# A change to a kernel

A Trainium2 kernel in raw Bass. Each change is traced through the code before it is run; then its result is given, and at the end why.

## The inputs

From the reference program:

~~~python
D_MODEL = 1024
BATCH = 1
SEQ = 512
DEPTH = 1
GRID_W = 64
CTX_LEN = 256
D_CONV = 512
CONV_W = 3
D_RWKV = 512
HEAD_SIZE = 64
N_RWKV_HEADS = D_RWKV // HEAD_SIZE
D_MIX = D_CONV + D_RWKV
D_DECAY_LORA = 64
D_AAA_LORA = 64
D_GATE_LORA = 128
COL_SIZES = (D_CONV, D_CONV, D_CONV, D_RWKV, D_RWKV, D_RWKV, D_GATE_LORA, D_DECAY_LORA, D_DECAY_LORA, D_AAA_LORA, D_AAA_LORA)
COL_SPLITS = (512, 1024, 1536, 2048, 2560, 3072, 3200, 3264, 3328, 3392)
D_IN_PROJ = 3 * D_CONV + 3 * D_RWKV + D_GATE_LORA + 2 * D_DECAY_LORA + 2 * D_AAA_LORA
N_KEYS = 128
N_EXPERTS = N_KEYS * N_KEYS
PEER_HEADS = 8
PEER_TOPK = 16
D_QUERY = 256
D_HALF = D_QUERY // 2
PEER_CHUNK = 128
NORM_EPS = 1e-6
LNX_EPS = 64e-5
kernel_name = 'hybrid_conv_rwkv7_peer_dit_layer'
_drawn_inputs = setup_inputs
def setup_inputs(seed: int = 0) -> dict:
    key = jax.random.key(seed)
    ks = jax.random.split(key, 25)
    L, D = DEPTH, D_MODEL
    def nrm(k, shape, s):
        return jax.random.normal(k, shape, jnp.float32) * s
    return {
        'x': nrm(ks[0], (BATCH, SEQ, D), 1.0),
        'c': nrm(ks[1], (BATCH, D), 1.0),
        'ctx': nrm(ks[2], (BATCH, CTX_LEN, D), 1.0),
        'c_ctx': nrm(ks[3], (D,), 1.0),
        'w_mod': nrm(ks[4], (L, D, 6 * D), 0.5 * D ** -0.5),
        'b_mod': nrm(ks[5], (L, 6 * D), 0.01),
        'norm_gains': 1.0 + nrm(ks[6], (L, 4, D), 0.05),
        'w_in': nrm(ks[7], (L, D, D_IN_PROJ), D ** -0.5),
        'w_out': nrm(ks[8], (L, D_MIX, D), D_MIX ** -0.5),
        'conv_w': nrm(ks[9], (L, CONV_W, D_CONV), CONV_W ** -0.5),
        'tshift_mu': jax.random.uniform(ks[10], (L, 2, 3, D_RWKV), jnp.float32, 0.0, 0.5),
        'decay_w0': jax.random.uniform(ks[11], (L, 2, D_RWKV), jnp.float32, -6.0, 0.0),
        'decay_w2': nrm(ks[12], (L, 2, D_DECAY_LORA, D_RWKV), 0.5 * D_DECAY_LORA ** -0.5),
        'iclr_a0': nrm(ks[13], (L, 2, D_RWKV), 0.5),
        'iclr_a2': nrm(ks[14], (L, 2, D_AAA_LORA, D_RWKV), 0.5 * D_AAA_LORA ** -0.5),
        'gate_w2': nrm(ks[15], (L, D_GATE_LORA, D_RWKV), D_GATE_LORA ** -0.5),
        'k_k': 0.85 + nrm(ks[16], (L, D_RWKV), 0.05),
        'k_a': 1.0 + nrm(ks[17], (L, D_RWKV), 0.05),
        'r_k': nrm(ks[18], (L, N_RWKV_HEADS, HEAD_SIZE), 0.1),
        'lnx_g': 1.0 + nrm(ks[19], (L, D_RWKV), 0.05),
        'lnx_b': nrm(ks[20], (L, D_RWKV), 0.01),
        'peer_wq': nrm(ks[21], (L, D, PEER_HEADS * D_QUERY), D ** -0.5),
        'peer_subkeys': nrm(ks[22], (L, PEER_HEADS, 2, N_KEYS, D_HALF), D_HALF ** -0.5),
        'peer_u': nrm(ks[23], (L, N_EXPERTS, D), D ** -0.5),
        'peer_v': nrm(ks[24], (L, N_EXPERTS, D), D ** -0.5),
    }
def setup_inputs(seed=0):
    import zlib
    import numpy as np
    out = dict(_drawn_inputs(seed))
    spreads = {}
    factors = {'lnx_b': 5.396}
    for name, (base, spread) in spreads.items():
        noise = np.random.default_rng([zlib.crc32(name.encode()), seed]).standard_normal(out[name].shape)
        drawn = base * np.exp(spread * noise) if base else spread * noise
        out[name] = __import__('jax').numpy.asarray(drawn.astype(out[name].dtype))
    for name, factor in factors.items():
        out[name] = (out[name] * factor).astype(out[name].dtype)
    return out
~~~

## The kernel

This version passes the check below. Parts that the changes do not touch are left out, as marked.

~~~python
import concourse.bass as bass
from concourse import mybir
from contextlib import ExitStack
F32 = mybir.dt.float32
U32 = mybir.dt.uint32
ALU = mybir.AluOpType
ACT = mybir.ActivationFunctionType
AX = mybir.AxisListType
P = 128
D = 1024
KT = D // P
T = 512
TC = 256
TT = T + TC
NT = T // P
NTC = TC // P
GRID = 64
DH = 64
PAIRS = 4
C = 64
NCH = TT // C
NXC = T // C
NB = 4
MOD_SLABS = [(0, 256), (256, 512), (768, 512), (1280, 512), (1792, 256)]
NORM_EPS = 1e-6
LNX_EPS = 64e-5
DECAY = 0.6065306597126334
HEADS = 8
# ... lines 29 to 35 stand in the diff
 CV0, CV1, CV2) = range(18)
NPAR = 18
(C0_R, C0_K, C0_V, OMKA) = range(18, 22)
NPP = 22
LINKS = 14
SUB = 16
TRI = DH // SUB * (SUB * DH + SUB)
RING = 8
def layer(nc, x, c, ctx_in, c_ctx, w_mod, b_mod, norm_gains, w_in, w_out, conv_w, tshift_mu,
          decay_w0, decay_w2, iclr_a0, iclr_a2, gate_w2, k_k, k_a, r_k, lnx_g, lnx_b,
          peer_wq, peer_subkeys, peer_u, peer_v, out):
    with ExitStack() as stack:
        _layer(nc, stack, x, c, ctx_in, c_ctx, w_mod, b_mod, norm_gains, w_in, w_out, conv_w, tshift_mu,
               decay_w0, decay_w2, iclr_a0, iclr_a2, gate_w2, k_k, k_a, r_k, lnx_g, lnx_b,
               peer_wq, peer_subkeys, peer_u, peer_v, out)
def _layer(nc, stack, x, c, ctx_in, c_ctx, w_mod, b_mod, norm_gains, w_in, w_out, conv_w, tshift_mu,
           decay_w0, decay_w2, iclr_a0, iclr_a2, gate_w2, k_k, k_a, r_k, lnx_g, lnx_b,
           peer_wq, peer_subkeys, peer_u, peer_v, out):
    ARENA = 53120
    MOD = ARENA - 2048 - 7 * D
    arena = stack.enter_context(nc.sbuf_tensor("arena", [P, ARENA], F32))
    psum_all = stack.enter_context(nc.psum_tensor("banks", [P, 8 * 512], F32))
    psum = [psum_all[:, 512 * i:512 * i + 512] for i in range(8)]
    class Cut:
        def __init__(self, at, end=ARENA):
            self.at, self.end = at, end
        def __call__(self, *shape):
            n = 1
            for s in shape:
                n *= s
            a = arena[:, self.at:self.at + n]
            self.at += n
            assert self.at <= self.end, (self.at, self.end)
            if len(shape) == 2:
                a = a.rearrange("p (a b) -> p a b", b=shape[1])
            elif len(shape) == 3:
                a = a.rearrange("p (a b c) -> p a b c", b=shape[1], c=shape[2])
            elif len(shape) == 4:
                a = a.rearrange("p (a b c d) -> p a b c d", b=shape[1], c=shape[2], d=shape[3])
            return a
    def sem(name):
        return stack.enter_context(nc.semaphore(name))
# ... lines 78 to 90 left out
    pc_all = keep(2 * PAIRS, NCH)
# ... lines 92 to 119 left out
    k_sh = cut(TT)
    v_sh = cut(TT)
    r_sh = cut(T)
    kk = cut(TT)
# ... lines 124 to 131 left out
    e1 = cut(TT)
    e2 = cut(TT)
    e3 = cut(TT)
    t1 = cut(TT)
    t2 = cut(TT)
    rk = cut(T)
    PP_AT = cut.at
    pp = cut(NPP)
    scan_keep = cut(TT)
    conv_in = [t1[:, 0:T], e1[:, 0:T]]
# ... lines 142 to 147 left out
    BKb = cut(2, NCH, P)
    KRb = cut(2, NCH, P)
    VSb = cut(NCH, P)
    CO, XO = 1, TC + 3
# ... lines 152 to 180 left out
    LE, LO, SV, IK = [LE0, LE1, LE2, LE3], [LO0, LO1, LO2, LO3], [SV0, SV1, SV2, SV3], [IK0, IK1, IK2, IK3]
# ... lines 182 to 197 left out
    rows = cut(4, D)
    g1row, sh2row, a2row, g2row = (rows[:, i, :] for i in range(4))
    all_rows = rows.rearrange("p a b -> p (a b)")
# ... lines 201 to 253 left out
    posf = table_bank[:, 32:48]
    expert_f32 = table_bank[:, 48:64]
    cand_number = table_bank[:, 64:128]
    v16 = [v16a, v16b]
    def v3(a):
        return a.rearrange("p (i c) -> p i c", c=P)
    def heads3(a):
        return a[:, 0:NB * DH].rearrange("p (i c) -> p i c", c=DH)
    bk_dram = nc.dram_tensor("bk_scratch", [2 * PAIRS, P, NCH * P], F32, kind="Internal").ap()
    kr_dram = nc.dram_tensor("kr_scratch", [2 * PAIRS, P, NCH * P], F32, kind="Internal").ap()
    vs_dram = nc.dram_tensor("vs_scratch", [PAIRS, P, NCH * P], F32, kind="Internal").ap()
    tri_dram = nc.dram_tensor("tri_scratch", [2 * 2 * NB * TRI], F32, kind="Internal").ap()
    inv_dram = nc.dram_tensor("inv_scratch", [2, 2 * NB * 8, SUB * SUB], F32, kind="Internal").ap()
    cond_loaded = sem("cond_then_subkeys_loaded")
    param_rows_loaded = sem("param_rows_loaded")
    latents_loaded = [sem(f"latents_loaded{i}") for i in range(NT)]
    context_loaded = [sem(f"context_loaded{i}") for i in range(NTC)]
    wmod_loaded = [sem(f"wmod_loaded{i}") for i in range(len(MOD_SLABS))]
    constants_made = sem("constants_made")
    silu_made = sem("silu_made")
    params_transposed = sem("params_transposed")
    param_columns_made = sem("param_columns_made")
    mod_products = sem("mod_products")
    mod_rows_moved = sem("mod_rows_moved")
    mod_columns_made = sem("mod_columns_made")
    square_sums = sem("square_sums")
    roots_made = sem("roots_made")
    vector_steps = sem("vector_steps")
    normed_rows = sem("normed_rows")
    rows_transposed = sem("rows_transposed")
    hT_latent = sem("hT_latent_columns")
    hT_context = sem("hT_context_columns")
    win_loaded = [sem(f"win_loaded{i}") for i in range(3)]
    projections_made = sem("projections_made")
    projections_evacuated = sem("projections_evacuated")
    lora_loaded = sem("lora_loaded")
    aux_products = sem("aux_products")
    aux_evacuated = sem("aux_evacuated")
    shifted = sem("shifted")
    kk_ready = sem("kk_ready")
    decay_sums = sem("decay_sums")
# ... lines 295 to 300 stand in the diff
    bonus_product_in = sem("bonus_product_in")
    conv_steps = sem("conv_steps")
    bonus_made = sem("bonus_made")
    stage3_vector_done = sem("stage3_vector_done")
    masks_made = sem("masks_made")
    front_loaded = [sem(f"front_loaded{d}") for d in range(2)]
    values_loaded = [sem(f"values_loaded{d}") for d in range(2)]
    reads_loaded = [sem(f"reads_loaded{d}") for d in range(2)]
    identities_placed = sem("identities_placed")
    front_products = [sem(f"front_products{d}") for d in range(2)]
    front_scalar = [sem(f"front_scalar_moves{d}") for d in range(2)]
    front_vector = [sem(f"front_vector_moves{d}") for d in range(2)]
    back_products = [sem(f"back_products{d}") for d in range(2)]
    back_scalar = [sem(f"back_scalar_moves{d}") for d in range(2)]
    back_vector = [sem(f"back_vector_moves{d}") for d in range(2)]
    triangles_saved = sem("triangles_saved")
    triangles_loaded = sem("triangles_loaded")
    base_steps = sem("base_inverse_steps")
    inverses_saved = sem("inverses_saved")
    base_loaded = sem("base_loaded")
    base_spread = sem("base_spread")
    state_read = sem("state_read")
    state_read_split = sem("state_read_split")
    y_from_state = sem("y_from_state")
    chunk_applied = sem("chunk_applied")
    state_written = sem("state_written")
    y_from_chunk = sem("y_from_chunk")
    y_summed = sem("y_summed")
    rows_loaded = sem("rows_loaded")
    bias_rows_loaded = sem("bias_rows_loaded")
    wout_loaded = [sem(f"wout_half_loaded{i}") for i in range(2)]
    row_weights_loaded = [wmod_loaded[0], sem("row_weights_loaded")]
    ROW_LOADS_BEFORE = [16, 0]
    silu_spread = sem("silu_spread")
    modulation_rows = sem("modulation_rows")
    modulation_rows_moved = sem("modulation_rows_moved")
    rows_finished = sem("rows_finished")
    head_norm_vector = sem("head_norm_vector")
    head_norm_scalar = sem("head_norm_scalar")
    y_transposed = sem("y_transposed")
    y_moved = sem("y_moved")
# ... lines 342 to 393 left out
    ITEMS = [[0, 1, 2, 3], [3, 2, 1, 0]]
# ... lines 395 to 403 left out
    def bcast(m, rows, cols):
        w = cols.stop - cols.start
        return m[rows, cols].unsqueeze(1).broadcast_to([rows.stop - rows.start, NB, w])
# ... lines 407 to 410 left out
    LOW, HIGH, ALL = slice(0, DH), slice(DH, P), slice(0, P)
# ... lines 412 to 417 left out
    def head_rows(g):
        if g < 3:
            return ysum[:, g], ysum[:, 3]
        x = [slice(0, 2), slice(2, NXC)][g - 3]
# ... lines 422 to 456 left out
    def move_tiles(p, tiles, src):
        dst = ysum[:, p].rearrange("p a b -> p (a b)").rearrange("p (t c k) -> p t c k", c=2, k=DH)
        src = src.rearrange("p (t h k) -> p t h k", h=2, k=DH)
        for c, rows in ((0, LOW), (1, HIGH)):
            for out_rows, h in ((LOW, 1), (HIGH, 0)):
                i = nc.scalar.activation(dst[out_rows, tiles, c, :], src[rows, :, h, :], ACT.Identity)
# ... lines 463 to 473 left out
    def sync4(sp, conv_load):
        def own_slice(m, d):
            b = m % 3
            return slice(ORDER[d][b] * NB * P, (ORDER[d][b] + 1) * NB * P)
        def front_loads(m):
            p = m // 3
            for d in range(2):
# ... lines 481 to 486 left out
                sp.dma_start(KRs[:, d].rearrange("p a b -> p (a b)"), kr_dram[2 * p + d][:, src]).then_inc(front_loaded[d], 16)
# ... lines 488 to 492 left out
        def read_loads(m):
# ... lines 494 to 496 left out
            for d in range(2):
                src = own_slice(m, d)
                sp.dma_start(LE[m % 4][LOW, d, :], kr_dram[2 * p + d][LOW, src]).then_inc(reads_loaded[d], 16)
                sp.dma_start(LO[m % 4][HIGH, d, :], kr_dram[2 * p + d][HIGH, src]).then_inc(reads_loaded[d], 16)
        def triangles_out(m, d):
# ... lines 502 to 508 left out
            dst = tri_dram.rearrange("(d i h e) -> d h i e", d=2, h=2, e=TRI)[d][:, :, 0:DH * DH].rearrange("h i (r c) -> h r i c", c=DH)
            sp.dma_start(dst[0], tri[LOW, d]).then_inc(triangles_saved, 16)
            sp.dma_start(dst[1], tri[HIGH, d]).then_inc(triangles_saved, 16)
# ... lines 512 to 554 left out
        sp.wait_ge(spilled_done, 16 * 5 * PAIRS)
# ... lines 556 to 579 left out
    def pool_masks(pool):
# ... lines 581 to 593 left out
        for d in range(2):
            sg_ = 1 - 2 * d
            for tile, ops in ((msk_e, (ALU.is_gt, ALU.is_ge)), (msk_o, (ALU.is_ge, ALU.is_gt))):
                for h in range(2):
                    for rows in (LOW, HIGH):
                        a = tile[rows, d, DH * h:DH * h + DH]
# ... lines 600 to 618 left out
        for d in range(2):
            for l in range(2):
                put(nc.gpsimd.tensor_copy(lvl[HIGH, d, l, 0:DH], lvl[HIGH, d, l, DH:P]))
        put(nc.gpsimd.tensor_copy(own_block[HIGH, 0:DH], own_block[HIGH, DH:P]))
# ... lines 623 to 625 left out
    def pool4(pool):
        pool.wait_ge(pair_dir_ready, 2 * PAIRS)
        pool.wait_ge(aux_products, 7 * PAIRS)
        pool.wait_ge(spilled_done, 16 * 5 * PAIRS)
        placed = [0]
        def identities(k):
            for rows in (LOW, HIGH):
                placed[0] += 1
                nc.gpsimd.tensor_copy(IK[k][rows, :, :, rows], ident[rows, rows].unsqueeze(1).unsqueeze(1).broadcast_to(
                    [DH, 2, NB, DH])).then_inc(identities_placed, 1)
                pool.wait_ge(identities_placed, placed[0])
        S = slice(0, 8 * 2 * NB)
# ... lines 638 to 664 left out
        def spread(n):
# ... lines 666 to 668 left out
            own = own_block[:, 0:DH].rearrange("p (a b) -> p a b", b=SUB).unsqueeze(1).broadcast_to([P, NB, DH // SUB, SUB])
            for w, dst in enumerate((ZZ, XX)):
                for d in range(2):
# ... lines 672 to 675 left out
                    nc.gpsimd.tensor_tensor(dst[:, d].rearrange("p i (a b) -> p i a b", b=SUB), src, own, ALU.mult).then_inc(base_spread, 1)
# ... lines 677 to 697 left out
    def scalar4(act, conv_copy):
        def copies(mm, i, which):
# ... lines 700 to 710 left out
            for d in range(2):
                xc = NB * ORDER[d][cb] + ITEMS[d][i] - TC // C
                src = [C1, C2][which][:, P * d:P * d + P]
                nc.scalar.activation(Yb[HIGH, xc, d, which, :], src[HIGH, 0:DH], ACT.Identity)
                last = nc.scalar.activation(Yb[LOW, xc, d, which, :], src[LOW, DH:P], ACT.Identity)
            last.then_inc([y_from_state, y_from_chunk][which], 1)
        def pair_moved(p):
            act.wait_ge(y_transposed, p + 1)
            for h in range(2):
                move_tiles(p, slice(2 * h, 2 * h + 2), W2[0][:, 2 * P * h:2 * P * h + 2 * P]).then_inc(y_moved, 1)
# ... lines 721 to 726 left out
        def turned_keys(m, d):
# ... lines 728 to 733 left out
            for rows, other in ((LOW, HIGH), (HIGH, LOW)):
                nc.scalar.activation(BQ[m % 3][rows, d, :, rows], src[rows, :, rows], ACT.Identity)
                last = nc.scalar.activation(IK[m % 4][rows, d, :, other], src[rows, :, other], ACT.Identity)
# ... lines 737 to 804 left out
    def vector4(dve, conv_rows):
# ... lines 806 to 813 left out
        def advance(mm, i):
# ... lines 815 to 819 left out
            for d in range(2):
                c = NB * ORDER[d][cb] + ITEMS[d][i]
                dst = v3(SV[nb % 4][:, d])[:, ITEMS[d][ni]]
                if ni == 0:
                    dve.wait_ge(front_scalar[d], NFS * nb + FS["v"])
                for rows in (LOW, HIGH):
                    last = nc.vector.tensor_scalar(dst[rows, rows], C2[rows, P * d + rows.start:P * d + rows.stop],
                                                   pc_all[rows, 2 * cp + d, c:c + 1], None, ALU.mult)
            last.then_inc(state_written, 1)
        def even_products(m, d):
# ... lines 830 to 839 left out
            nc.vector.tensor_tensor(NBD[LOW, d], g[LOW, :, 0:DH], bcast(msk_e[:, d], LOW, slice(0, DH)), ALU.mult)
            nc.vector.tensor_tensor(BQ[m % 3][LOW, d, :, DH:P], g[LOW, :, DH:P], bcast(msk_e[:, d], LOW, slice(DH, P)), ALU.mult)
            nc.vector.tensor_tensor(v3(LE[m % 4][:, d])[HIGH], g[HIGH], bcast(msk_e[:, d], HIGH, ALL), ALU.mult).then_inc(front_vector[d], 1)
        def odd_products(m, d):
            g = v3(W1[d][:, :])
            dve.wait_ge(front_products[d], NFP * m + FP["g"])
            nc.vector.tensor_tensor(NBD[HIGH, d], g[HIGH, :, DH:P], bcast(msk_o[:, d], HIGH, slice(DH, P)), ALU.mult)
            nc.vector.tensor_tensor(BQ[m % 3][HIGH, d, :, 0:DH], g[HIGH, :, 0:DH], bcast(msk_o[:, d], HIGH, slice(0, DH)), ALU.mult)
            nc.vector.tensor_tensor(v3(LO[m % 4][:, d])[LOW], g[LOW], bcast(msk_o[:, d], LOW, ALL), ALU.mult).then_inc(front_vector[d], 1)
        def corrections(m, level):
            for d in range(2):
                dve.wait_ge(back_products[d], NBP * m + BP[["a0", "t0"][level]])
                nc.vector.tensor_tensor(AA[:, d], heads3(B[d]), bcast(lvl[:, d, level], ALL, LOW), ALU.mult).then_inc(back_vector[d], 1)
        def add_product(m, dst, step):
            for d in range(2):
                dve.wait_ge(back_products[d], NBP * m + BP[step])
                nc.vector.tensor_tensor(dst[:, d], heads3(B[d]), dst[:, d], ALU.add).then_inc(back_vector[d], 1)
        def gate_pair(p):
            dve.wait_ge(y_moved, 2 * p + 2)
            dve.wait_ge(bonus_shifted, 1)
            gate_tiles(dve, p, slice(0, T), 2 * p)
# ... lines 861 to 911 left out
    def tensor4(pe, conv_product):
# ... lines 913 to 932 left out
        def apply_chunk(mm, i):
# ... lines 934 to 948 left out
            for d in range(2):
                ci = ITEMS[d][i]
                m = nc.tensor.matmul(C2[:, P * d:P * d + P], v3(QQ[mm % 2][:, d])[:, ci], RB[:, d], start=True, stop=last)
                if not last:
                    for cols in (LOW, HIGH):
# ... lines 954 to 967 left out
        def by_head(dst, left, right):
            for rows in (LOW, HIGH):
                m = nc.tensor.matmul(dst(rows), left(rows), right(rows), start=True, stop=True)
            return m
        def head_products(bank, left, right, s):
            four(lambda i: by_head(lambda rows: bank[rows, DH * i:DH * i + DH], lambda rows: left[rows, i], lambda rows: right[rows, i]), s)
        def head_turns(bank, left, s):
            four(lambda i: by_head(lambda rows: bank[rows, DH * i:DH * i + DH], lambda rows: left[rows, i],
                                   lambda rows: ident[rows, rows]), s)
        def products(m, d):
# ... lines 978 to 981 left out
            def even_and_odd(i):
                nc.tensor.matmul(W2[d][:, P * i:P * i + P], keys[LOW, d, i], KRs[LOW, d, i], start=True, stop=True)
                return nc.tensor.matmul(W1[d][:, P * i:P * i + P], keys[HIGH, d, i], KRs[HIGH, d, i], start=True, stop=True)
# ... lines 985 to 995 left out
        def do(m, nxt, chain):
# ... lines 997 to 1036 left out
            for d in range(2):
                pe.wait_ge(back_vector[d], NBV * m + BV["x1"])
                pe.wait_ge(front_scalar[d], NFS * m + FS["bk"])
                four(lambda i: by_head(lambda rows: B[d][rows, P * i:P * i + P], lambda rows: XX[rows, d, i],
                                       lambda rows: BQ[m % 3][rows, d, i]), back_products[d])
# ... lines 1042 to 1091 left out
    def sync5(sp):
# ... lines 1093 to 1096 left out
        def row(dst, src):
            sp.dma_start(dst, src.unsqueeze(0).broadcast_to([P, D])).then_inc(rows_loaded, 16)
# ... lines 1099 to 1170 left out
    def move_columns(act, t):
        for h in range(2):
            act.wait_ge(h2_transposed, 2 * t + h + 1)
            dst = h2T[:, 4 * h:4 * h + 4, P * t - P:P * t] if t else h2T0[:, 4 * h:4 * h + 4]
            nc.scalar.activation(dst, v3(psum[h][:, :]), ACT.Identity).then_inc(h2_columns, 1)
# ... lines 1176 to 1197 left out
    def scalar5(act):
# ... lines 1199 to 1214 left out
        move_tiles(PAIRS - 1, slice(0, 1), psum[4][:, 0:P]).then_inc(y_moved, 1)
# ... lines 1216 to 1228 left out
        move_tiles(PAIRS - 1, slice(1, NT), psum[1][:, 0:3 * P]).then_inc(y_moved, 1)
# ... lines 1230 to 1249 left out
    def vector5(dve):
# ... lines 1251 to 1260 left out
        gate_tiles(dve, PAIRS - 1, slice(0, P), 2 * PAIRS - 2)
# ... lines 1262 to 1378 left out
    def pool6(pool):
        def gather(kind, g, hi, j, first):
            ring, table, sems, used = [(u_ring, peer_u[0], u_rows, dots), (v_ring, peer_v[0], v_rows, experts_added)][kind]
            if not (first and hi == 0 and j < RING):
                pool.wait_ge(used, NSL * g + j + 1 - RING)
            pool.indirect_dma_start(ring[:, j % RING, :], None, table,
                                    bass.IndirectOffsetOnAxis(ap=idx[:, hi % 4, j:j + 1].bitcast(U32), axis=0)
# ... lines 1386 to 1520 left out
    def vector6(dve):
# ... lines 1522 to 1658 left out
        gate_tiles(dve, PAIRS - 1, slice(P, T), 2 * PAIRS)
# ... lines 1660 to 1705 left out
        def finish_last():
# ... lines 1707 to 1711 left out
            for h in range(2):
                cols = slice(512 * h, 512 * h + 512)
# ... lines 1714 to 1866 left out
        pair_loads(PAIRS - 1, False, True)
        def conv_load(q, j):
            sp.wait_ge(projections_made, 3 * (q + PAIRS) + j + 1)
            at = ((4, 8, 0)[j] + q) * P
            sp.dma_start(wring[:, j], win_v[:, :, at:at + P]).then_inc(win_loaded[j], 16)
        for q in range(2):
            for j in range(3):
                conv_load(q, j)
        sync4(sp, conv_load)
        for stage in later_stages["sync"]:
            stage(sp)
    @block.gpsimd
    def _(pool):
        n = [0]
        def put(i, done=constants_made):
            n[0] += 1
            i.then_inc(done, 1)
            pool.wait_ge(done, n[0])
        put(nc.gpsimd.memset(ident, 0.0))
        put(nc.gpsimd.memset(head_ones, 0.0))
        put(nc.gpsimd.memset(eps[:, 0:1], NORM_EPS))
        put(nc.gpsimd.memset(eps[:, 1:2], 1e-12))
        put(nc.gpsimd.memset(eps[:, 2:3], LNX_EPS))
        put(nc.gpsimd.memset(eps[:, 3:4], 0.0))
        put(nc.gpsimd.memset(par[:, PAIRS], 0.0))
        put(nc.gpsimd.affine_select(out=ident, in_=ident, compare_op=ALU.not_equal, fill=1.0, base=0,
                                    pattern=[[-1, P]], channel_multiplier=1))
        put(nc.gpsimd.memset(head_ones[0:DH, 0:DH], 1.0))
        put(nc.gpsimd.memset(head_ones[DH:P, DH:P], 1.0))
        assert pool_masks(pool) == n_masks
        pool.wait_ge(hT_latent, KT)
        pool.wait_ge(hT_context, KT)
        n[0] = 0
        pool.wait_ge(silu_made, 2)
        for tile in (lora, kraw, vraw, rraw, VSb, KRb):
            put(nc.gpsimd.memset(tile, 0.0), pads_zeroed)
        nc.gpsimd.tensor_copy(silb, silu_col[:, :, 0:1].broadcast_to([P, KT, DT])).then_inc(silu_spread, 1)
        nc.gpsimd.memset(row_pick, 0.0).then_inc(silu_spread, 1)
        pool.wait_ge(silu_spread, 2)
        for g in range(P // DT):
            nc.gpsimd.memset(row_pick[DT * g:DT * g + 1, :], 1.0).then_inc(silu_spread, 1)
# ... lines 1908 to 1925 stand in the diff
    def _(act):
        act.wait_ge(cond_loaded, 32)
        nc.scalar.activation(ccs, cc, ACT.Sigmoid).then_inc(silu_made, 1)
        act.wait_ge(constants_made, 6)
        def move_mod_rows(i):
            at, w = MOD_SLABS[i]
            act.wait_ge(mod_products, i + 1)
            nc.scalar.activation(modrow[0:2, at:at + w], MOD_ROWS[i], ACT.Identity).then_inc(mod_rows_moved, 1)
        for i in range(NTC + NT):
            if i == NTC:
                move_mod_rows(0)
                move_mod_rows(1)
            elif i == NTC + 2:
                move_mod_rows(2)
            if i < NTC:
                act.wait_ge(context_loaded[i], 16)
                src = ctxn[:, i, :]
            else:
                act.wait_ge(latents_loaded[i - NTC], 16)
                src = xn[:, i - NTC, :]
            nc.scalar.activation(sq, src, ACT.Square, accum_out=ssq[:, i:i + 1]).then_inc(square_sums, 1)
            act.wait_ge(square_sums, i + 1)
            nc.scalar.activation(rstd[:, i:i + 1], ssq[:, i:i + 1], ACT.Sqrt, bias=eps[:, 0:1],
                                 scale=1.0 / D).then_inc(roots_made, 1)
        move_mod_rows(3)
        move_mod_rows(4)
        act.wait_ge(mod_columns_made, 3)
        for k in range(KT):
            act.wait_ge(rows_transposed, [2, 2, 2, 2, 4, 5, 7, 8][k])
            nc.scalar.activation(hT[:, k, TC:TT], psum[LATENT_BANKS[k]][:, 0:T], ACT.Identity, bias=shsc[:, k, 0:1],
                                 scale=tab[:, k, 0:1]).then_inc(hT_latent, 1)
        act.wait_ge(projections_made, 1)
        nc.scalar.activation(lo_w[:, TC:TT], psum[0][:, 0:T], ACT.Tanh)
        nc.scalar.activation(lo_w[:, 0:TC], psum[1][:, 0:TC], ACT.Tanh).then_inc(projections_evacuated, 1)
        act.wait_ge(projections_made, 2)
        nc.scalar.activation(lo_a[:, TC:TT], psum[2][:, 0:T], ACT.Identity)
        nc.scalar.activation(lo_a[:, 0:TC], psum[3][:, 0:TC], ACT.Identity).then_inc(projections_evacuated, 1)
        act.wait_ge(projections_made, 3)
        nc.scalar.activation(lo_g, psum[4][:, 0:T], ACT.Sigmoid).then_inc(projections_evacuated, 1)
        def move_parts(p, e):
            act.wait_ge(modulation_rows, 4 * p + 2 * e + 1)
            nc.scalar.activation(row_parts, psum[7][:, 0:T], ACT.Identity).then_inc(modulation_rows_moved, 1)
        def move_row(s):
            act.wait_ge(modulation_rows, 2 * s + 2)
            nc.scalar.activation(all_rows[:, bass.ds(s * T, T)], psum[7][:, 0:T], ACT.Identity).then_inc(modulation_rows_moved, 1)
        def pair(p, first):
            def aux(d, which):
                act.wait_ge(aux_products, 7 * p + [[1, 3], [2, 4]][d][which])
                if which == 0 and (d or not first):
                    act.wait_ge(decay_sums, 2 * p + d)
                if which == 1 and not first:
                    act.wait_ge(pair_dir_ready, 2 * p - 1 + d)
                dst, col = [decay_sig, aa[:, d]][which], 2 * which + d
                bx, bc = LOW_RANK_BANKS[d][which]
                nc.scalar.activation(dst[:, TC:TT], psum[bx][:, 0:T], ACT.Sigmoid, bias=bias4[:, col:col + 1])
                nc.scalar.activation(dst[:, 0:TC], psum[bc][:, 0:TC], ACT.Sigmoid,
                                     bias=bias4[:, col:col + 1]).then_inc(aux_evacuated, 1)
            def factors(d):
# ... lines 1984 to 1989 stand in the diff
            act.wait_ge(projections_made, 3 * p + 4)
            if first:
                act.wait_ge(pads_zeroed, 8)
            else:
                act.wait_ge(shifted, 3 * p)
            nc.scalar.activation(kraw[:, XO:XO + T], psum[0][:, 0:T], ACT.Identity)
            nc.scalar.activation(kraw[:, CO:CO + TC], psum[1][:, 0:TC], ACT.Identity).then_inc(projections_evacuated, 1)
            act.wait_ge(pair_biases, p + 1)
            aux(0, 0)
            act.wait_ge(projections_made, 3 * p + 5)
            nc.scalar.activation(rraw[:, 1:1 + T], psum[2][:, 0:T], ACT.Identity).then_inc(projections_evacuated, 1)
            if not first:
                move_row(2 * p - 1)
            aux(1, 0)
            aux(0, 1)
            aux(1, 1)
            act.wait_ge(shifted, 3 * p + 1)
            nc.scalar.activation(sqk, k_sh, ACT.Square, scale=pp[:, K_K:K_K + 1]).then_inc(kk_ready, 1)
            move_parts(p, 0)
            act.wait_ge(projections_made, 3 * p + 6)
            nc.scalar.activation(vraw[:, XO:XO + T], psum[3][:, 0:T], ACT.Identity)
            nc.scalar.activation(vraw[:, CO:CO + TC], psum[4][:, 0:TC], ACT.Identity).then_inc(projections_evacuated, 1)
            act.wait_ge(aux_products, 7 * p + 5)
            nc.scalar.activation(t2[:, TC:TT], psum[5][:, 0:T], ACT.Sqrt, bias=eps[:, 1:2])
            nc.scalar.activation(t2[:, 0:TC], psum[6][:, 0:TC], ACT.Sqrt, bias=eps[:, 1:2]).then_inc(aux_evacuated, 1)
            move_row(2 * p)
            factors(0)
            move_parts(p, 1)
            act.wait_ge(shifted, 3 * p + 3)
            if not first:
                act.wait_ge(spilled_done, 16 * 5 * p)
            v_c = v_sh.rearrange("p (n c) -> p n c", c=C)
            nc.scalar.activation(VSb[0:DH, :, DH:P], v_c[0:DH], ACT.Identity).then_inc(vs_ready, 1)
            nc.scalar.activation(VSb[DH:P, :, 0:DH], v_c[DH:P], ACT.Identity).then_inc(vs_ready, 1)
            act.wait_ge(aux_products, 7 * p + 6)
            nc.scalar.activation(gate[:, p, :], psum[2][:, 0:T], ACT.Identity).then_inc(aux_evacuated, 1)
            factors(1)
        pair(0, True)
        with act.Fori(1, PAIRS) as p:
            pair(p, False)
        act.wait_ge(pair_dir_ready, 2 * PAIRS)
        credit(act, conv_steps, 8)
        def conv_copy(q):
            act.wait_ge(projections_made, 3 * q + 3 * PAIRS + 4)
            act.wait_ge(conv_steps, 4 * q + 4)
            nc.scalar.activation(conv_in[q % 2], psum[CONV_BANKS[q][0]][:, 0:T], ACT.Identity).then_inc(projections_evacuated, 1)
        conv_copy(0)
        move_row(2 * PAIRS - 1)
        conv_copy(1)
        scalar4(act, conv_copy)
        for stage in later_stages["scalar"]:
            stage(act)
    @block.vector
    def _(dve):
        n_dv = [0]
        dve.wait_ge(silu_made, 1)
        nc.vector.tensor_tensor(silu_col.rearrange("p k v -> p v k"), cc, ccs, ALU.mult).then_inc(silu_made, 1)
        def normed(t):
            src = ctxn[:, t, :] if t < NTC else xn[:, t - NTC, :]
            dve.wait_ge(roots_made, t + 1)
            nc.vector.reciprocal(rstd[:, t:t + 1], rstd[:, t:t + 1]).then_inc(normed_rows, 1)
            dve.wait_ge(normed_rows, 2 * t + 1)
            nc.vector.tensor_scalar(xs[:, t, :], src, rstd[:, t:t + 1], None, ALU.mult).then_inc(normed_rows, 1)
        for t in range(NTC):
            normed(t)
        dve.wait_ge(params_transposed, 1)
        nc.vector.tensor_copy(pcolA[:, 0:24], psum[1][:, 0:24]).then_inc(param_columns_made, 1)
        dve.wait_ge(params_transposed, 2)
        nc.vector.tensor_copy(par[:, 0:PAIRS].rearrange("p r i -> p i r"),
                              psum[7][:, 0:4 * NPAR].rearrange("p (i r) -> p i r", r=PAIRS)).then_inc(param_columns_made, 1)
        dve.wait_ge(constants_made, 10)
        nc.vector.tensor_copy(mix_diag, head_ones).then_inc(param_columns_made, 1)
        for t in range(NTC, NTC + NT):
            normed(t)
        dve.wait_ge(mod_products, len(MOD_SLABS) + 1)
        dve.wait_ge(param_columns_made, 3)
        nc.vector.tensor_tensor(shsc, psum[0][:, 0:32].rearrange("p (a b) -> p a b", b=2),
                                pcolA[:, 0:16].unsqueeze(2).broadcast_to([P, 16, 2]), ALU.add).then_inc(mod_columns_made, 1)
        dve.wait_ge(mod_columns_made, 1)
        nc.vector.tensor_scalar(tab, shsc[:, 8:16], 1.0, None, ALU.add).then_inc(mod_columns_made, 1)
        dve.wait_ge(mod_columns_made, 2)
        nc.vector.tensor_tensor(tab, tab, pcolA[:, 16:24].unsqueeze(2).broadcast_to([P, 8, 2]),
                                ALU.mult).then_inc(mod_columns_made, 1)
        dve.wait_ge(mod_columns_made, 3)
        for k in range(KT):
            dve.wait_ge(rows_transposed, [1, 1, 1, 1, 3, 3, 6, 6][k])
            nc.vector.tensor_scalar(hT[:, k, 0:TC], psum[CONTEXT_BANKS[k // 2]][:, TC * (k % 2):TC * (k % 2) + TC],
# ... lines 2077 to 2079 left out
        def chunks(a):
            return a.rearrange("p (n c) -> p n c", c=C)
        def pair(p, first):
            n_dv[0] = 0
            base = p * PAIR_STEPS
            def link(ins):
                n_dv[0] += 1
                ins.then_inc(vector_steps, 1)
                dve.wait_ge(vector_steps, base + n_dv[0])
            def shift(raw, off, cols, dst, dst0, c0, mp, mn):
                o = dst[:, dst0:dst0 + cols]
                link(nc.vector.tensor_scalar(o, raw[:, off:off + cols], pp[:, c0:c0 + 1], None, ALU.mult))
                link(nc.vector.scalar_tensor_tensor(o, raw[:, off - 1:off - 1 + cols], pp[:, mp:mp + 1], o, ALU.mult, ALU.add))
                return nc.vector.scalar_tensor_tensor(o, raw[:, off + 1:off + 1 + cols], pp[:, mn:mn + 1], o, ALU.mult, ALU.add)
            if not first:
                dve.wait_ge(aux_evacuated, 6 * p)
            nc.vector.tensor_copy(pp[:, 0:NPAR], par[:, p, :]).then_inc(pair_params, 1)
            dve.wait_ge(pair_params, 6 * p + 1)
            nc.vector.tensor_scalar(pp[:, C0_R:C0_R + 3], pp[:, MP_R:MP_R + 3], -1.0, 1.0, ALU.mult, ALU.add).then_inc(pair_params, 1)
            nc.vector.tensor_scalar(pp[:, OMKA:OMKA + 1], pp[:, K_A:K_A + 1], -1.0, 1.0, ALU.mult, ALU.add).then_inc(pair_params, 1)
            dve.wait_ge(pair_params, 6 * p + 3)
            nc.vector.tensor_tensor(pp[:, C0_R:C0_R + 3], pp[:, C0_R:C0_R + 3], pp[:, MN_R:MN_R + 3], ALU.subtract).then_inc(pair_params, 3)
            dve.wait_ge(pair_params, 6 * p + 6)
            dve.wait_ge(projections_evacuated, 3 * p + 4)
            link(shift(kraw, CO, TC, k_sh, 0, C0_K, MP_K, MN_K))
            shift(kraw, XO, T, k_sh, TC, C0_K, MP_K, MN_K).then_inc(shifted, 1)
            def cumulate(d):
                dve.wait_ge(aux_evacuated, 6 * p + 1 + d)
                if d or not first:
                    dve.wait_ge(decay_factors, 2 * p + d)
                link(nc.vector.tensor_tensor_scan(cs, scan_keep, decay_sig, 0.0, ALU.mult, ALU.add))
                if d == 0:
                    link(nc.vector.tensor_copy(cum_with, cs))
                    nc.vector.tensor_tensor(cum_before, cs, decay_sig, ALU.subtract).then_inc(decay_sums, 1)
                else:
                    tot = chunks(cs)[:, :, C - 1:C].broadcast_to([P, NCH, C])
                    link(nc.vector.tensor_tensor(chunks(cum_before), tot, chunks(cs), ALU.subtract))
                    nc.vector.tensor_tensor(cum_with, cum_before, decay_sig, ALU.add).then_inc(decay_sums, 1)
            def products(d):
                dve.wait_ge(decay_factors, 2 * p + d + 1)
                dve.wait_ge(aux_evacuated, 6 * p + 3 + d)
                if not first:
                    dve.wait_ge(spilled_done, 16 * 5 * p)
# ... lines 2123 to 2143 stand in the diff
            dve.wait_ge(projections_evacuated, 3 * p + 6)
            if not first:
                dve.wait_ge(vs_ready, 2 * p)
            link(shift(vraw, CO, TC, v_sh, 0, C0_V, MP_V, MN_V))
# ... lines 2148 to 2154 stand in the diff
            nc.vector.tensor_tensor(bonus[:, p, :], psum[7][:, 0:T], v_sh[:, TC:TT], ALU.mult).then_inc(bonus_made, 1)
            cumulate(1)
            dve.wait_ge(aux_evacuated, 6 * p + 4)
            nc.vector.tensor_copy(bias4, par[:, p + 1, W0_F:W0_F + 4]).then_inc(pair_biases, 1)
            products(1)
            return n_dv[0]
        n = pair(0, True)
        assert n == PAIR_STEPS, n
        with dve.Fori(1, PAIRS) as p:
            pair(p, False)
        def rows_of(a):
            return a.rearrange("p (n c) -> p n c", c=GRID)
        def conv_rows(q):
            banks = CONV_BANKS[q]
            nc.vector.tensor_copy(pp[:, 0:NPAR], par[:, q, :]).then_inc(pair_params, 1)
            dve.wait_ge(pair_params, q + 6 * PAIRS + 1)
            dve.wait_ge(projections_evacuated, q + 3 * PAIRS + 4)
            dve.wait_ge(projections_made, 3 * q + 3 * PAIRS + 5)
            nc.vector.tensor_tensor(t2[:, 0:T], conv_in[q % 2], psum[banks[1]][:, 0:T], ALU.mult).then_inc(conv_steps, 1)
            dve.wait_ge(conv_steps, 4 * q + 9)
            nc.vector.tensor_scalar(cs[:, 0:T], t2[:, 0:T], pp[:, CV1:CV1 + 1], None, ALU.mult).then_inc(conv_steps, 1)
            dve.wait_ge(conv_steps, 4 * q + 10)
            z, o = rows_of(t2[:, 0:T]), rows_of(cs[:, 0:T])
            nc.vector.scalar_tensor_tensor(o[:, :, 1:], z[:, :, :-1], pp[:, CV0:CV0 + 1], o[:, :, 1:],
                                           ALU.mult, ALU.add).then_inc(conv_steps, 1)
            dve.wait_ge(conv_steps, 4 * q + 11)
            nc.vector.scalar_tensor_tensor(o[:, :, :-1], z[:, :, 1:], pp[:, CV2:CV2 + 1], o[:, :, :-1],
                                           ALU.mult, ALU.add).then_inc(conv_steps, 1)
            dve.wait_ge(conv_steps, 4 * q + 12)
            dve.wait_ge(projections_made, 3 * q + 3 * PAIRS + 6)
            nc.vector.tensor_tensor(yconv[:, q, :], psum[banks[2]][:, 0:T], cs[:, 0:T], ALU.mult).then_inc(stage3_vector_done, 1)
        for q in range(2):
            conv_rows(q)
        vector4(dve, conv_rows)
        for stage in later_stages["vector"]:
            stage(dve)
    @block.tensor
    def _(pe):
        pe.wait_ge(constants_made, 8)
        pe.wait_ge(silu_made, 2)
        def mod_rows(i):
# ... lines 2196 to 2206 left out
        def turn_context(k):
            for t in range(NTC):
                at = TC * (k % 2) + P * t
# ... lines 2210 to 2246 left out
        def project(j, bx, bc, loads):
            pe.wait_ge(win_loaded[j], loads)
            for k in range(KT):
                m = nc.tensor.matmul(psum[bx][:, 0:T], wring[:, j, k, :], hT[:, k, TC:TT], start=k == 0, stop=k == KT - 1)
                if bc is not None:
                    m = nc.tensor.matmul(psum[bc][:, 0:TC], wring[:, j, k, :], hT[:, k, 0:TC], start=k == 0, stop=k == KT - 1)
            m.then_inc(projections_made, 1)
        pe.wait_ge(win_loaded[0], 16)
        for k in range(KT):
            pe.wait_ge(hT_latent, k + 1)
            nc.tensor.matmul(psum[0][:, 0:T], wring[:, 0, k, :], hT[:, k, TC:TT], start=k == 0, stop=k == KT - 1)
            pe.wait_ge(hT_context, k + 1)
            m = nc.tensor.matmul(psum[1][:, 0:TC], wring[:, 0, k, :], hT[:, k, 0:TC], start=k == 0, stop=k == KT - 1)
# ... lines 2260 to 2264 left out
        def low_rank(which):
            src = [lo_w, lo_a][which]
            for d, rows in enumerate((LOW, HIGH)):
                nc.tensor.matmul(psum[LOW_RANK_BANKS[d][which][0]][:, 0:T], lora[rows, d, which, :], src[rows, TC:TT], start=True, stop=True)
            for d, rows in enumerate((LOW, HIGH)):
                nc.tensor.matmul(psum[LOW_RANK_BANKS[d][which][1]][:, 0:TC], lora[rows, d, which, :], src[rows, 0:TC], start=True,
# ... lines 2271 to 2286 left out
        def pair(p, first):
# ... lines 2288 to 2310 left out
            nc.tensor.matmul(psum[5][:, 0:T], head_ones, sqk[:, TC:TT], start=True, stop=True)
            nc.tensor.matmul(psum[6][:, 0:TC], head_ones, sqk[:, 0:TC], start=True, stop=True).then_inc(aux_products, 1)
# ... lines 2313 to 2324 left out
        def conv_product(q, j, half=None):
# ... lines 2326 to 2333 left out
            for k in range(KT) if half is None else range(4 * half, 4 * half + 4):
                m = nc.tensor.matmul(psum[CONV_BANKS[q][j]][:, 0:T], wring[:, j, k, :], hT[:, k, TC:TT], start=k == 0, stop=k == KT - 1)
# ... lines 2336 to 2373 left out
~~~

## The check

Each version is built for the chip and then run in the instruction-level simulator with its race detector on. The run must end, and the outputs must be finite and agree with the reference within bounds. A version can fail by a data race, a semaphore race, a deadlock, NaN or inf, wrong values, a read of memory that it has not written, or a refusal by the build. The simulator fills memory that was never written with NaN and refuses most reads of bytes that still belong to an earlier tile.

## Change 1, to the kernel above

~~~diff
--- before.py
+++ after.py
@@ -29,7 +29,7 @@
 KEYS = 128
 TOPK = 16
 ROWS = [(0, 1, 16), (1, 1, 8), (2, 1, 5), (3, 1, 4), (4, 1, 3), (5, 3, 2), (8, 8, 1)]
-PAIR_STEPS = 40
+PAIR_STEPS = 31
 DT = 32
 NCAND = sum(m * w for _, m, w in ROWS)
 (MP_R, MP_K, MP_V, MN_R, MN_K, MN_V, W0_F, W0_B, A0_F, A0_B, K_K, K_A, R_K, LNX_G, LNX_B,
@@ -295,6 +295,8 @@
     decay_factors = sem("decay_factors")
     pair_dir_ready = sem("pair_dir_ready")
     vs_ready = sem("vs_ready")
+    keys_normed = sem("keys_normed")
+    reads_scaled = sem("reads_scaled")
     spilled_done = sem("spilled")
     pads_zeroed = sem("pads_zeroed")
     pair_params, pair_biases = sem("pair_params"), sem("pair_biases")
@@ -1908,18 +1910,35 @@
             pool.wait_ge(silu_spread, 3 + g)
         put(nc.gpsimd.memset(scan_keep, 1.0), pads_zeroed)
         put(nc.gpsimd.memset(scan_keep.rearrange("p (n c) -> p n c", c=C)[:, :, 0:1], 0.0), pads_zeroed)
-        def spills(p):
+        def scale_reads(p, d, first):
+            def chunks(a):
+                return a.rearrange("p (n c) -> p n c", c=C)
+            pool.wait_ge(decay_factors, 2 * p + d + 1)
+            pool.wait_ge(keys_normed, p + 1)
+            pool.wait_ge(shifted, 3 * p + 2)
+            if not first:
+                pool.wait_ge(spilled_done, 16 * 5 * p)
+            f1, f2, kk3, r3 = chunks(e1), chunks(e2), chunks(kk), chunks(r_sh)
+            later = slice(TC // C, NCH)
+            k = [0]
+            for rows, own, other in ((LOW, LOW, HIGH), (HIGH, HIGH, LOW)):
+                for dst, a, f in ((KRb[rows, d, :, own], kk3[rows], f1[rows]), (KRb[rows, d, later, other], r3[rows], f2[rows, later])):
+                    k[0] += 1
+                    nc.gpsimd.tensor_tensor(dst, a, f, ALU.mult).then_inc(reads_scaled, 1)
+                    pool.wait_ge(reads_scaled, 8 * p + 4 * d + k[0])
+        def spills(p, first):
             pool.wait_ge(vs_ready, 2 * p + 2)
             apart(pool)
             pool.dma_start(vs_dram[p], VSb.rearrange("p a b -> p (a b)")).then_inc(spilled_done, 16)
             for d in range(2):
+                scale_reads(p, d, first)
+                pool.dma_start(kr_dram[2 * p + d], KRb[:, d].rearrange("p a b -> p (a b)")).then_inc(spilled_done, 16)
                 pool.wait_ge(pair_dir_ready, 2 * p + d + 1)
                 apart(pool)
                 pool.dma_start(bk_dram[2 * p + d], BKb[:, d].rearrange("p a b -> p (a b)")).then_inc(spilled_done, 16)
-                pool.dma_start(kr_dram[2 * p + d], KRb[:, d].rearrange("p a b -> p (a b)")).then_inc(spilled_done, 16)
-        spills(0)
+        spills(0, True)
         with pool.Fori(1, PAIRS) as p:
-            spills(p)
+            spills(p, False)
         for stage in later_stages["pool"]:
             stage(pool)
     @block.scalar
@@ -1984,6 +2003,7 @@
                 act.wait_ge(decay_sums, 2 * p + d + 1)
                 if d or not first:
                     act.wait_ge(pair_dir_ready, 2 * p + d)
+                    act.wait_ge(reads_scaled, 8 * p + 4 * d)
                 nc.scalar.activation(e1, cum_before, ACT.Exp, scale=-DECAY)
                 nc.scalar.activation(e3, cum_with, ACT.Exp, scale=DECAY)
                 nc.scalar.activation(e2, cum_with, ACT.Exp, scale=-DECAY).then_inc(decay_factors, 1)
@@ -2123,21 +2143,19 @@
                 link(nc.vector.tensor_scalar(t1, aa[:, d], pp[:, K_A:K_A + 1], pp[:, OMKA:OMKA + 1], ALU.mult, ALU.add))
                 link(nc.vector.tensor_tensor(t1, t1, k_sh, ALU.mult))
                 k3 = chunks(t1)
-                f1, f2, f3, kk3, r3 = chunks(e1), chunks(e2), chunks(e3), chunks(kk), chunks(r_sh)
+                f2, f3 = chunks(e2), chunks(e3)
                 lo, hi = slice(0, DH), slice(DH, P)
                 link(nc.vector.tensor_tensor(BKb[lo, d, :, DH:P], k3[lo], f3[lo], ALU.mult))
                 link(nc.vector.tensor_tensor(BKb[hi, d, :, 0:DH], k3[hi], f3[hi], ALU.mult))
                 link(nc.vector.scalar_tensor_tensor(t1, kk, -1.0, aa[:, d], ALU.mult, ALU.mult))
                 link(nc.vector.tensor_tensor(BKb[lo, d, :, 0:DH], k3[lo], f3[lo], ALU.mult))
                 link(nc.vector.tensor_tensor(BKb[hi, d, :, DH:P], k3[hi], f3[hi], ALU.mult))
-                link(nc.vector.tensor_tensor(KRb[lo, d, :, 0:DH], kk3[lo], f1[lo], ALU.mult))
-                link(nc.vector.tensor_tensor(KRb[hi, d, :, DH:P], kk3[hi], f1[hi], ALU.mult))
-                link(nc.vector.tensor_tensor(KRb[lo, d, TC // C:, DH:P], r3[lo], f2[lo, TC // C:], ALU.mult))
-                link(nc.vector.tensor_tensor(KRb[hi, d, TC // C:, 0:DH], r3[hi], f2[hi, TC // C:], ALU.mult))
                 at = C - 1 if d == 0 else 0
                 nc.vector.tensor_copy(pc_all[:, p * 2 + d, :], f2[:, :, at]).then_inc(pair_dir_ready, 1)
             cumulate(0)
             dve.wait_ge(projections_evacuated, 3 * p + 5)
+            if not first:
+                dve.wait_ge(reads_scaled, 8 * p)
             shift(rraw, 1, T, r_sh, 0, C0_R, MP_R, MN_R).then_inc(shifted, 1)
             dve.wait_ge(shifted, 3 * p + 2)
             nc.vector.scalar_tensor_tensor(rk, r_sh, pp[:, R_K:R_K + 1], k_sh[:, TC:TT], ALU.mult, ALU.mult).then_inc(bonus_product_in, 1)
@@ -2148,7 +2166,10 @@
             shift(vraw, XO, T, v_sh, TC, C0_V, MP_V, MN_V).then_inc(shifted, 1)
             dve.wait_ge(aux_evacuated, 6 * p + 5)
             link(nc.vector.reciprocal(t2, t2))
-            link(nc.vector.scalar_tensor_tensor(kk, k_sh, pp[:, K_K:K_K + 1], t2, ALU.mult, ALU.mult))
+            if not first:
+                dve.wait_ge(reads_scaled, 8 * p)
+            nc.vector.scalar_tensor_tensor(kk, k_sh, pp[:, K_K:K_K + 1], t2, ALU.mult, ALU.mult).then_inc(keys_normed, 1)
+            dve.wait_ge(keys_normed, p + 1)
             products(0)
             dve.wait_ge(aux_products, 7 * p + 7)
             dve.wait_ge(shifted, 3 * p + 3)
~~~

### Trace

1. The hunks in order.
 - `PAIR_STEPS` goes from 40 to 31; it scales `base` for `vector_steps`.
 - New semaphores `keys_normed` and `reads_scaled`.
 - Pool gains `scale_reads`: it reads `kk`, `r_sh`, `e1`, `e2` and writes `KRb`. The `kr_dram` DMA moves ahead of the `bk_dram` DMA.
 - Scalar `factors(d)` gains `act.wait_ge(reads_scaled, 8 * p + 4 * d)`.
 - Vector `products` loses four `KRb` links. The `r_sh` shift gains a wait on `reads_scaled`.
 - The `kk` write gains a wait on `reads_scaled` and swaps its `link` for `keys_normed`.

2. Link count. Each `products` loses 4 links and runs twice per pair, so 8 go. The `kk` write was a ninth link. 40 - 9 = 31, so `assert n == PAIR_STEPS, n` holds and `base = p * PAIR_STEPS` stays exact: 0, 31, 62, 93.

3. Operands of the Pool products. `kk3[rows]` is 64 partitions by 12 by 64, and so are `f1[rows]` and `KRb[rows, d, :, own]`. With `later = slice(4, 12)`, `r3[rows]` has 512/64 = 8 chunks and `f2[rows, later]` also has 8. All of it is SBUF, which GpSimd may use. LOW takes columns 0:64 for `kk` and 64:128 for `r`, HIGH the reverse, matching the four removed lines. The first four chunks of the read part remain the zeros that `put(nc.gpsimd.memset(tile, 0.0), pads_zeroed)` wrote, on the same engine and waited for.

4. Inputs of the Pool products. Does Pool read `kk` too early? The `kk` write increments `keys_normed` once per pair, and Pool waits for p + 1: 1, 2, 3, 4. `r_sh` is signalled by the second `shifted` of a pair, and Pool waits for 3p + 2. `e1` and `e2` come before `decay_factors`; the count 2p + d + 1 rides on the `e2` activation, the last of three on Scalar's FIFO. Vector itself waits on that same count in `products`. The four inputs are covered. Vector's own later reads of `kk` have `dve.wait_ge(keys_normed, p + 1)`.

5. `KRb` reuse. At p = 1 Pool waits `spilled_done` 80, which is all five DMAs of pair 0. Could a pair-1 DMA supply part of the 80? The first, `vs_dram[1]`, follows `vs_ready` 4, and Scalar's `VSb` writes for pair 1 follow their own wait for 80. Both `kr` DMAs follow Pool's wait. None can fill it early. Within a pair, the `kr` DMA follows `pool.wait_ge(reads_scaled, 8 * p + 4 * d + k[0])` with k = 4, so its source has been fully written.

6. `reads_scaled` arithmetic. Pool raises it to 4 after (0,0), 8 after (0,1), 16 after pair 1, 32 after pair 3. Scalar's `factors(1)` of pair 0 waits for 4 before rewriting `e1`; `factors(0)` of pair 1 waits for 8; `factors(1)` of pair 3 waits for 28. Vector's `r_sh` and `kk` writes of pair 1 wait for 8, of pair 3 for 24. Only Pool increments it, each time after waiting for the previous one, so no wait is ambiguous.

7. Does a cycle arise? In pair 0 Pool first needs `vs_ready` 2, which Scalar issues after `factors(0)`. Scalar's `factors(1)` then needs 4, which Pool reaches from `decay_factors` 1, `keys_normed` 1 and `shifted` 2, all already on the way. Pool's `pair_dir_ready` 1 comes from Vector's `products(0)`, which does not wait on Pool. At pair 1 Vector waits for 8, which needs `decay_factors` 2, raised in pair 0 from Vector's `cumulate(1)`. No circle.

8. What happens after the last pair? Pool's `scale_reads(3, 1)` reads `e1` and `e2` and ends with `reads_scaled` at 32. Which printed waits reach 32? In the loops the largest are 28 on Scalar and 24 on Vector; no wait for 32 exists outside Pool. `e1` has another owner: `conv_in = [t1[:, 0:T], e1[:, 0:T]]`.

9. The writer of that alias is Scalar, in `conv_copy(1)`: `nc.scalar.activation(conv_in[q % 2], psum[CONV_BANKS[q][0]][:, 0:T], ACT.Identity)` writes `e1[:, 0:512]`, eight of the twelve chunks that Pool's `kk3[rows] * f1[rows]` reads. Its predecessor is `act.wait_ge(pair_dir_ready, 2 * PAIRS)`, that is 8. That count comes from Vector's `pc_all` copy. Before the change, Vector's `KRb` links stood before that copy, so 8 also meant `e1` had been read. Now it says nothing of Pool's last four products.

10. Can the other waits of `conv_copy(1)` close it? `conv_steps` must reach 8, and `credit(act, conv_steps, 8)` is worded as granting 8 beforehand, in keeping with Vector's first wait there at 9. `projections_made` must reach 19, which is PE's first convolution product of q = 1. `move_row(7)` waits for `modulation_rows` 16, also from PE. The loads for q = 0 and 1 run in `conv_load` before `sync4`, thus before `sp.wait_ge(spilled_done, 16 * 5 * PAIRS)`. PE's own waits in `conv_product` are left out; `reads_scaled` is new and the diff adds no wait on it to PE.

11. Could Pool always be done by then? Pool enters `scale_reads(3, 1)` after `decay_factors` 8, but also after `scale_reads(3, 0)`, the `kr` DMA, `pair_dir_ready` 7, `apart` and the `bk` DMA. Vector goes from `decay_factors` 8 to `pair_dir_ready` 8 on its own. Nothing ties Vector's finish to Pool's four products; the Trainium skill's overview states that engines run in parallel and meet only through semaphores. Relative speed is not an order.

12. Remaining places. `conv_copy(0)` writes `t1`, which Pool never reads. `conv_rows` writes `t2` and `cs`, also unread by Pool. The `front_loads` and `read_loads` of `sync4`, and `pool4`, wait for `spilled_done` 320, which follows every Pool product.

13. Weighing. The loop itself is well guarded in both directions. The exit is not: Scalar's write of `e1` for the second convolution tile is unordered with Pool's last read of `e1`, because the wait for `pair_dir_ready` 8 lost its meaning when the reads moved engine. Only an unseen PE wait could restore an order. The forecast is a data race on `e1`.

Verdict before the run: it fails with a data race (chance of passing: 10 in 100).

### Result

The version failed with a data race.

~~~text
RaceCondition: Single-core race (core 0)
WRITE(arena) without proper synchronization with prior op READ(arena) which is Pool instruction #122, but this WRITE is only synchronized with Pool instructions through #119.
Prior Instruction I-911 :  PL TensorTensor wait:S[spilled]>=R[Pool_tmp_878] out=[dt.float32@arena_set+42770:[[53120, 64], [128, 12], [1, 64]]] in=[dt.float32@arena_set+26876:[[53120, 64], [1, 768]], dt.float32@arena_set+33020:[[53120, 64], [1, 768]]] op=AluOpType.mult  update:S[reads_scaled]++1
Current Instruction I-6240 : ACT Activation wait:S[conv_steps]>=8 out=[dt.float32@arena_set+33020:[[53120, 128], [1, 512]]] in=[dt.float32@banks_set+2560:[[4096, 128], [1, 512]], 0, 1, 0] func=ActivationFunctionType.Identity  update:S[projections_evacuated]++1
~~~

## Trying a fix

Step 9 found this: the message's READ is Pool #122, `kk` times `e1` at 33020, and the WRITE at 33020, 512 wide, is `conv_copy(1)`. Scalar must hear of Pool's last products, so count 32 on `reads_scaled` belongs beside its exit wait.

~~~diff
--- before.py
+++ after.py
@@ -2049,4 +2049,5 @@
             pair(p, False)
         act.wait_ge(pair_dir_ready, 2 * PAIRS)
+        act.wait_ge(reads_scaled, 8 * PAIRS)
         credit(act, conv_steps, 8)
         def conv_copy(q):
~~~

`reads_scaled` reaches 8 * 4 = 32 only after Pool's last product, so every later Scalar write of `e1` follows it. Pool's last products need `decay_factors` 8, which Scalar has already raised, and `pair_dir_ready` 7 from Vector, so no cycle shows. The remaining risk is an early write in the left-out stage 4 lines on Vector or Sync over `kk`, `r_sh` or `e2`; most such writes likely follow loads gated by `spilled_done` 320. Chance of passing: 87 in 100.

The patched version passed the check.

The pass confirms that waiting for 32 closes the reported race and adds no deadlock; the patched version was not run on a chip. It cures the fault, but standing before `conv_copy(0)` it also holds back that copy into `t1` and `move_row(2 * PAIRS - 1)`. By the printed lines it could stand just before `conv_copy(1)`; that placement was not run. The forecast's remark on stage 4 writes was a guess at left-out lines.

## Why change 1 failed

Before the change Vector read `e1` in links placed before the `pc_all` copy, so `act.wait_ge(pair_dir_ready, 2 * PAIRS)` protected these bytes. The deciding rule is the Trainium skill's overview page's: engines run in parallel and meet only through semaphores. A chip is therefore exposed too: a late Pool could read convolution data as `e1`. How often is not run.

The trace in hindsight. The forecast was right. Steps 8, 9 and 11 decided it, and they hold: Pool's last count is 32, the Scalar waits in the loop stop at 28, and relative speed is no order. Step 10 left one doubt, PE's unprinted waits in `conv_product`; the message settles it, since the write was synchronized with Pool only through #119. Step 10 also took `credit` by its wording, its body being unprinted; the reported wait confirms the threshold only. The patched version's pass fits the link count of step 2 and the absence of a cycle in step 7.

To carry over. When reads of a buffer move to another engine, find every later overwrite of those bytes, aliases after the loop included, and check that it is ordered after the new reader's last read, by its own wait or through a chain of waits, and not only after the engine that used to read.
